# A change to a kernel

A Trainium2 kernel in raw Bass. Each change is traced through the code before it is run; then its result is given, and at the end why.

## The inputs

From the reference program:

~~~python
D_MODEL = 1024
BATCH = 1
SEQ = 1024
DEPTH = 1
DEC_BATCH = 8
DEC_SEQ = 8
PAST_LEN = 8192
PAGE_SIZE = 128
D_MIX = D_MODEL
POOL_WIDTH = D_MIX // 2
POOL_WINDOWS = (2, 4, 8, 16)
N_POOL_GROUPS = len(POOL_WINDOWS)
POOL_GROUP = POOL_WIDTH // N_POOL_GROUPS
POOL_BUF = max(POOL_WINDOWS) - 1
GLA_WIDTH = D_MIX - POOL_WIDTH
GLA_HEADS = 4
GLA_HEAD_V = GLA_WIDTH // GLA_HEADS
GLA_HEAD_K = GLA_HEAD_V // 2
GLA_KEY = GLA_HEADS * GLA_HEAD_K
GLA_GATE_RANK = 16
GLA_GATE_NORM = 16.0
GLA_CHUNK = 64
IN_SIZES = (POOL_WIDTH, GLA_KEY, GLA_KEY, GLA_WIDTH, GLA_GATE_RANK, GLA_WIDTH)
D_IN = sum(IN_SIZES)
D_FF = 2816
N_ADA = 9
EPS = 1e-6
kernel_name = "hymba_pool_gla_macaron_adaln_step"
_drawn_inputs = setup_inputs
def setup_inputs(seed: int = 0) -> dict:
    key = jax.random.key(seed)
    ks = jax.random.split(key, 24)
    def nrm(k, shape, scale=1.0):
        return jax.random.normal(k, shape, jnp.float32) * scale
    return {
        "x_prompt": nrm(ks[0], (BATCH, SEQ, D_MODEL)),
        "x_sample": nrm(ks[1], (DEC_BATCH, DEC_SEQ, D_MODEL)),
        "state_pool": nrm(ks[2], (DEPTH, DEC_BATCH, POOL_BUF, POOL_WIDTH)),
        "state_gla": nrm(ks[3], (DEPTH, DEC_BATCH, GLA_HEADS, GLA_HEAD_K, GLA_HEAD_V), 0.5),
        "c_prompt": nrm(ks[4], (BATCH, D_MODEL)),
        "c_sample": nrm(ks[5], (DEC_BATCH, D_MODEL)),
        "ln_ffn1": 1.0 + nrm(ks[6], (DEPTH, D_MODEL), 0.05),
        "ln_mix": 1.0 + nrm(ks[7], (DEPTH, D_MODEL), 0.05),
        "ln_ffn2": 1.0 + nrm(ks[8], (DEPTH, D_MODEL), 0.05),
        "w_ada": nrm(ks[9], (DEPTH, D_MODEL, N_ADA * D_MODEL), 0.5 * D_MODEL ** -0.5),
        "b_ada": nrm(ks[10], (DEPTH, N_ADA * D_MODEL), 0.01),
        "w_ffn1_up": nrm(ks[11], (DEPTH, D_MODEL, 2 * D_FF), D_MODEL ** -0.5),
        "w_ffn1_down": nrm(ks[12], (DEPTH, D_FF, D_MODEL), D_FF ** -0.5),
        "w_in": nrm(ks[13], (DEPTH, D_MODEL, D_IN), D_MODEL ** -0.5),
        "w_gk2": nrm(ks[14], (DEPTH, GLA_GATE_RANK, GLA_KEY), GLA_GATE_RANK ** -0.5),
        "b_gk2": nrm(ks[15], (DEPTH, GLA_KEY), 0.1),
        "w_pool": nrm(ks[16], (DEPTH, N_POOL_GROUPS, POOL_GROUP, POOL_GROUP), POOL_GROUP ** -0.5),
        "pool_scale": 1.0 + nrm(ks[17], (DEPTH, POOL_WIDTH), 0.1),
        "gla_norm": 1.0 + nrm(ks[18], (DEPTH, GLA_HEAD_V), 0.05),
        "w_out": nrm(ks[19], (DEPTH, D_MIX, D_MODEL), D_MIX ** -0.5),
        "w_ffn2_up": nrm(ks[20], (DEPTH, D_MODEL, 2 * D_FF), D_MODEL ** -0.5),
        "w_ffn2_down": nrm(ks[21], (DEPTH, D_FF, D_MODEL), D_FF ** -0.5),
        "ln_final": 1.0 + nrm(ks[22], (D_MODEL,), 0.05),
    }
def setup_inputs(seed=0):
    import zlib
    import numpy as np
    out = dict(_drawn_inputs(seed))
    spreads = {}
    factors = {'ln_ffn1': 5.772, 'ln_ffn2': 8.0, 'pool_scale': 9.245, 'gla_norm': 25.813}
    for name, (base, spread) in spreads.items():
        noise = np.random.default_rng([zlib.crc32(name.encode()), seed]).standard_normal(out[name].shape)
        drawn = base * np.exp(spread * noise) if base else spread * noise
        out[name] = __import__('jax').numpy.asarray(drawn.astype(out[name].dtype))
    for name, factor in factors.items():
        out[name] = (out[name] * factor).astype(out[name].dtype)
    return out
~~~

## The kernel

This version passes the check below. Parts that the changes do not touch are left out, as marked.

~~~python
from contextlib import ExitStack
import numpy as np
import concourse.bass as bass
from concourse import mybir
F32 = mybir.dt.float32
F32R = mybir.dt.float32r
U32 = mybir.dt.uint32
ALU = mybir.AluOpType
ACT = mybir.ActivationFunctionType
P = 128
D = 1024
KT = D // P
SEQ = 1024
NSEQ, TSEQ = 8, 8
NS = NSEQ * TSEQ
TOK = SEQ + NS
F = 2816
NF = F // P
FB = 2
NB = NF // FB
CH0 = (0, 384, 768)
CHN = (384, 384, 320)
NC = 3
CMAX = 384
LASTP = CHN[2] - NS
HEADS, DK, DV = 4, 64, 128
GC = 64
PW = (2, 4, 8, 16)
HALO = 15
EW = HALO + LASTP + NSEQ * (HALO + TSEQ)
SB = HALO + LASTP
SW = HALO + TSEQ
EPS = 1e-6
NADA = 9
AU = 512
NAU = NADA * D // AU
AU_FIRST = NAU - NB
V_U, V_Q, V_K, V_V, V_GLR, V_OG = 0, 512, 768, 1024, 1536, 1552
PROJ = ([("glr", 0, V_GLR)] + [("k", j, V_K + P * j) for j in range(2)] + [("q", j, V_Q + P * j) for j in range(2)]
        + [("v", j, V_V + P * j) for j in range(4)] + [("og", j, V_OG + P * j) for j in range(4)]
        + [("u", j, V_U + P * j) for j in range(4)])
NPROJ = len(PROJ)
WSTART = 5
UNITS = []
# ... lines 45 to 49 left out
NU = len(UNITS)
_w = [[("p", _c, 3), ("p", _c, 4)] + [("w", _c - 1, _k) for _k in range(7)] for _c in range(NC)]
_p = [("p", 0, _u) for _u in range(9)]
NORMS = {4: (1, _p[:4], _p[4], _p[5:]), 5: (2, _w[1][:4], _w[1][4], _w[1][5:]), 6: (0, _w[2][:4], _w[2][4], _w[2][5:]),
         7: (1, [("p", 2, 5), ("p", 2, 6)], ("p", 2, 7), [("p", 2, _u) for _u in range(8, 12)])}
LAST_NORM = (4, 5, 7)
CORE = {10: "K0", 11: "U0", 12: "O0 K1", 13: "U1 Q0", 14: "O1 K2", 15: "U2 Q1", 16: "O2"}
IDX = {(kind, j): i for i, (kind, j, _) in enumerate(PROJ)}
RING = 3
W_F1, W_MIX, W_F2 = 0, NB * 6, NB * 6 + NU
NWS = 3
NX = 9
LATE = (0, 3, 6, KT)
PAIRS = (3, 3, 2)
R_BADA, R_LN1, R_LNM, R_LN2, R_BGK, R_PS, R_GN, R_END = 0, 72, 80, 88, 96, 98, 102, 103
C_ID, C_RM, C_RATIO, C_CM, C_SM, C_SEQ, C_SEL, C_END = 0, 128, 576, 636, 700, 764, 772, 782
# ... lines 66 to 79 left out
    def __init__(self, eng, sem):
        self.eng, self.sem, self.n, self.base, self.start = eng, sem, 0, None, 0
    def loop(self, i, per):
        self.base, self.start, self.per = i * per, self.n, per
    def end_loop(self, trips):
        assert self.n - self.start == self.per, (self.n - self.start, self.per)
        self.n = self.start + self.per * trips
        self.base = None
    def __call__(self, ins):
        self.n += 1
        ins.then_inc(self.sem, 1)
        self.eng.wait_ge(self.sem, self.n if self.base is None else self.base + self.n)
def program(nc, i, o):
    es = ExitStack()
    def sem(name):
        return es.enter_context(nc.semaphore(name))
    def sb(name, shape, dt=F32, ctx=es):
        return ctx.enter_context(nc.sbuf_tensor(name, shape, dt))
    with es:
# ... lines 99 to 104 left out
        tmp = sb("tmp", [P, 8 * CMAX])
        cst = sb("cst", [P, C_END])
        ones = sb("ones", [P, P])
        vec = sb("vec", [P, R_END + 1])
        ada = sb("ada", [P, NADA * KT, 9])
        coef = sb("coef", [P, 3, KT, 9])
        def tb(k):
            return tmp[:, k * CMAX:(k + 1) * CMAX]
        with ExitStack() as ffn:
# ... lines 114 to 131 left out
        with ExitStack() as mix:
# ... lines 133 to 137 left out
            og = sb("og", [P, 4, CMAX], F32, mix)
            E = sb("E", [P, 4, EW], F32, mix)
            attS = sb("attS", [P, 4, P], F32, mix)
            S = sb("S", [P, 3, 2, DV], F32, mix)
# ... lines 142 to 146 left out
            TA = sb("TA", [P, EW], F32, mix)
            TB = sb("TB", [P, EW], F32, mix)
# ... lines 149 to 156 left out
        ps = [es.enter_context(nc.psum_tensor(f"bank{b}", [P, 512], F32)) for b in range(8)]
# ... lines 158 to 165 left out
        s_whi = sem("weight_high"); s_wsp = sem("weight_split")
        s_up = [sem("up_done1"), sem("up_done2")]; s_down = [sem("down_done1"), sem("down_done2")]
        s_silu = [sem("silu1"), sem("silu2")]; s_a = [sem("act_product1"), sem("act_product2")]
        s_ahi = [sem("act_high1"), sem("act_high2")]; s_act = [sem("act_split1"), sem("act_split2")]
        s_xacc = [sem("residual1"), sem("residual2")]
        n_sq = sem("norm_square"); n_add = sem("norm_added"); n_ss = sem("norm_sum")
        n_y = sem("norm_rsqrt"); n_v = sem("norm_rsqrt_refined"); n_yk = sem("norm_scaled"); n_hi = sem("norm_high"); n_lo = sem("norm_split")
        s_dve = sem("dve_step"); s_acts = sem("act_step"); s_pool = sem("pool_step")
        m_ld = sem("mix_inputs_loaded"); m_unit = sem("mix_unit_done"); m_ev = sem("proj_copied")
        m_gk = sem("gate_logits"); m_gkr = sem("gate_logits_read")
        m_pa = sem("prep_by_act"); m_pd = sem("prep_by_dve")
        m_vt = sem("v_turned"); m_vc = sem("v_copied")
        m_buf = sem("pool_buffers_turned"); m_bufc = sem("pool_buffers_copied")
# ... lines 179 to 183 left out
        g_ss = sem("gla_sum"); g_y = sem("gla_rsqrt"); g_w = sem("gla_scaled"); g_f = sem("gla_gated"); g_hi = sem("gla_high"); g_lo = sem("gla_split")
# ... lines 185 to 190 left out
        def sample_rows(g):
            return E[:, g, SB:SB + NSEQ * SW].rearrange("p (s w) -> p s w", w=SW)
        def sample_u(g):
            return sample_rows(g)[:, :, HALO:SW]
        def seqs(ap):
            return ap.rearrange("p (s t) -> p s t", t=TSEQ)
        def norm_bank(q):
            return ps[7] if q >= 3 else ps[4 + q]
        def x_rows(t):
            if t < 3:
                return xin[:, t, :]
            return ws[:, t - 3, :] if t < 6 else tmp[:, D * (t - 6):D * (t - 5)]
        def square(q, k):
            return tb((6 if q < 3 else 0) + k % 2)
        def cols(w, c0):
            return w[:, c0:c0 + P].rearrange("(k p) n -> p k n", p=P)
        def unit_of(u, first):
            return (u % FB, u // FB) if first else divmod(u, NC)
        def ada_unit(u):
            return i["w_ada"][:, AU * u:AU * (u + 1)].rearrange("(k p) n -> p k n", p=P)
# ... lines 211 to 218 left out
            def load_w(n, slot, src):
                if not isinstance(n, int) or n >= NWS:
                    sp.wait_ge(s_wsp, n - NWS + 1)
                sp.dma_start(ws[:, slot, :].rearrange("p (k n) -> p k n", n=P) if len(src.shape) == 3 else ws[:, slot, :],
                             src).then_inc(s_ws[slot], 16)
            def load_ada(n, slot, src):
                if not isinstance(n, int) or n >= 2:
                    sp.wait_ge(s_apc, n - 1)
                sp.dma_start(aws[:, slot, :], src).then_inc(s_aw[slot], 16)
# ... lines 228 to 291 left out
        def _(pe):
            def split_product(out, w_hi, w_lo, x_hi, x_lo, depth):
                for k in range(depth):
                    for a, (l, r) in enumerate(((w_hi, x_hi), (w_hi, x_lo), (w_lo, x_hi))):
                        mm = pe.matmul(out, l(k), r(k), start=(k == 0 and a == 0), stop=(k == depth - 1 and a == 2))
                return mm
            def ada_rows(bank, k, w):
                q = k % 4
                return pe.matmul(bank[32 * q:32 * q + 32, :], csT[:, k, :], w, start=(k < 4), stop=(k >= 4))
            def ada_piece(n, k, slot):
                pe.wait_ge(s_aw[slot], n * 64 + 16 * (k // 2 + 1))
                ada_rows(ps[7], k, aws[:, slot, :]).then_inc(s_apc, 1)
            def ada_select(bank):
                for a in range(4):
                    mm = pe.matmul(bank[:, 10 * a:10 * a + 10], aev[:, P * a:P * (a + 1)], cst[:, C_SEL:C_SEL + 10],
                                   start=True, stop=True)
                mm.then_inc(s_asel, 1)
            def ones_sum(q, n):
                pe.wait_ge(n_add, KT * (q + 1))
                if q >= 4:
                    pe.wait_ge(n_v, q)
                pe.matmul(norm_bank(q)[:, 0:n], ones[:, :], tb(2)[:, 0:n], start=True, stop=True).then_inc(n_ss, 1)
# ... lines 314 to 360 left out
            def final_turn(t):
                w = P if t < 8 else NS
                if t >= 2:
                    pe.wait_ge(s_fo, t - 1)
                else:
                    pe.wait_ge(s_a[1], 6 * NB)
                pe.wait_ge(s_xacc[1], 24 * (NB - 1) + KT * (t // 3 + 1))
                for k in range(KT):
                    mm = pe.transpose(ps[2 * (t % 2) + k // 4][0:w, P * (k % 4):P * (k % 4 + 1)], xT[:, k, P * t:P * t + w], ident)
                mm.then_inc(s_ft, 1)
# ... lines 371 to 410 left out
            def unit(g):
                kind, c, u = UNITS[g]
                pe.wait_ge(s_wsp, W_MIX + g + 1)
                if g >= RING:
                    before, cb, ub = UNITS[g - RING]
                    if before == "p":
                        pe.wait_ge(m_ev, NPROJ * cb + ub + 1)
                    else:
                        pe.wait_ge(m_x, KT * cb + ub + 1)
                s, sl = g % 2, slice(CH0[c], CH0[c] + CHN[c])
                split_product(ps[g % RING][:, 0:CHN[c]], lambda k: mwh[:, s, P * k:P * (k + 1)], lambda k: mwl[:, s, P * k:P * (k + 1)],
                              lambda k: hh[:, k, sl], lambda k: hl[:, k, sl], KT).then_inc(m_unit, 1)
            def turn_v(c, h):
                pe.wait_ge(m_ev, NPROJ * c + IDX["v", h] + 1)
                v = 4 * c + h
                if v >= 2:
                    pe.wait_ge(m_vc, v - 1)
                if h < 2:
                    pe.wait_ge(m_gkr, 2 * (c + 1))
                for t in range(PAIRS[c] + (c == 2)):
                    w = NS if c == 2 and t == 2 else P
                    mm = pe.transpose(ps[5 + h % 2][0:w, P * t:P * (t + 1)], vtmp[:, P * t:P * t + w], ident)
                mm.then_inc(m_vt, 1)
            def keys_scores(c, p):
                t = 3 * c + p
                w = NS if t == 8 else P
                cs = slice(P * p, P * p + w)
                if p == 0:
                    pe.wait_ge(m_pd, 4 * (c + 1))
                if t:
                    pe.wait_ge(g_s, 2 * t)
                for j in range(2):
                    pe.transpose(ps[3 + j][0:w, 3 * P:4 * P], bs[:, j, cs], ident)
                for h in range(HEADS):
                    r = slice(DK * (h % 2), DK * (h % 2) + DK)
                    for a in range(w // GC):
                        cc = slice(P * p + GC * a, P * p + GC * (a + 1))
                        mm = pe.matmul(ps[3 + h % 2][GC * a:GC * (a + 1), GC * (h // 2):GC * (h // 2 + 1)],
                                       ks[r, h // 2, cc], qs[r, h // 2, cc], start=True, stop=True)
                mm.then_inc(g_at, 1)
            def update(c, p):
                t = 3 * c + p
                pe.wait_ge(g_am, t + 1)
                pe.wait_ge(m_vc, 4 * (c + 1))
                for a in range(2):
                    for h in range(HEADS):
                        mm = pe.matmul(ps[3 + a][DK * (h % 2):DK * (h % 2) + DK, P * (1 + h // 2):P * (2 + h // 2)],
                                       kdT[GC * a:GC * (a + 1), DK * h:DK * (h + 1)],
                                       vs[GC * a:GC * (a + 1), p, DV * h:DV * (h + 1)], start=True, stop=True)
                    mm.then_inc(g_u, 1)
            def output(c, p):
                t = 3 * c + p
                w = NS if t == 8 else P
                pe.wait_ge(g_am, t + 1)
                pe.wait_ge(m_vc, 4 * (c + 1))
                if t:
                    pe.wait_ge(g_w, t)
                if t < 8:
                    pe.wait_ge(g_s, 2 * t + 1)
                if t == 0:
                    pe.wait_ge(m_init, 2)
                for h in range(HEADS):
                    r = slice(DK * (h % 2), DK * (h % 2) + DK)
                    ob = ps[5 + h % 2][:, P * (h // 2):P * (h // 2) + w]
# ... lines 475 to 479 left out
                    else:
                        for s in range(NSEQ):
                            mm = pe.matmul(ob[:, TSEQ * s:TSEQ * (s + 1)], S0[r, h // 2, s, :],
                                           qs[r, h // 2, P * p + TSEQ * s:P * p + TSEQ * (s + 1)], start=False, stop=(s == NSEQ - 1))
                mm.then_inc(g_o, 1)
            def square_sum(c, p):
                t = 3 * c + p
                w = NS if t == 8 else P
                pe.wait_ge(g_sq, t + 1)
                pe.wait_ge(n_v, LAST_NORM[c] + 1)
                if t:
                    pe.wait_ge(g_w, t)
                if c == 2:
                    pe.wait_ge(m_bufc, 1)
                pe.matmul(ps[7][:, 0:4 * w], ones[:, :], tmp[:, 0:4 * w], start=True, stop=True).then_inc(g_ss, 1)
            def after(c, g):
                n = CHN[c]
                if g == 0:
                    square_sum(c, 2)
                if g < 2:
                    pe.wait_ge(g_am, 3 * c + 3)
                    pe.wait_ge(g_s, 2 * min(3 * c + 3, 8))
                else:
                    pe.wait_ge(m_zs, 4 * c + g - 1)
                pe.wait_ge(m_p, 4 * c + g + 1)
                np_ = n if c < 2 else LASTP
                mm = pe.matmul(ps[3 + g % 2][:, 0:np_], wp[:, g, :], E[:, g, HALO:HALO + np_], start=True, stop=True)
                if c == 2:
                    mm = pe.matmul(ps[3 + g % 2][:, np_:n], wp[:, g, :], sample_u(g), start=True, stop=True)
                mm.then_inc(m_z, 1)
                if c == 2 and g == 2:
                    pe.wait_ge(g_w, 9)
                    pe.wait_ge(m_win, 12)
                    pe.wait_ge(m_ev, NPROJ * NC)
                    for k in range(4):
                        mm = pe.transpose(ps[5][0:HALO, P * k:P * (k + 1)], halo[:, k, :], ident)
                    mm.then_inc(m_ut, 1)
                    for k in range(4):
                        mm = pe.transpose(ps[6][0:NS, P * k:P * (k + 1)], vtmp[:, NS * k:NS * (k + 1)], ident)
                    mm.then_inc(m_ut, 1)
            def sample_update(s):
                pe.wait_ge(g_kx, s + 1)
                if s >= 2:
                    pe.wait_ge(g_s0, s - 1)
                else:
                    pe.wait_ge(m_zs, 12)
                for h in range(HEADS):
                    mm = pe.matmul(ps[3 + s % 2][DK * (h % 2):DK * (h % 2) + DK, P * (h // 2):P * (h // 2 + 1)],
                                   kx[:, 256 * (s % 2) + DK * h:256 * (s % 2) + DK * (h + 1)],
                                   vs[0:NS, 2, DV * h:DV * (h + 1)], start=True, stop=True)
                mm.then_inc(g_su, 1)
            for g, (kind, c, u) in enumerate(UNITS):
                if kind == "p" and u == 0:
                    pe.wait_ge(n_lo, KT * (3 + c + 1))
                if kind == "w" and u == 0:
                    if c == 2:
                        for k in range(4):
                            after(2, k)
                    pe.wait_ge(m_zs, 4 * (c + 1))
                    pe.wait_ge(g_lo, c + 1)
                unit(g)
                for q, (nc_, _, s_sum, _) in NORMS.items():
                    if s_sum == (kind, c, u):
                        if q in (5, 6):
                            pe.wait_ge(g_w, 3 * (q - 4))
                        ones_sum(q, CHN[nc_])
                if kind == "w":
                    if c == 2 and u < NSEQ // 2:
                        sample_update(2 * u)
                        sample_update(2 * u + 1)
                    continue
                if c and u < 4:
                    after(c - 1, u)
                if u == 3:
                    if c == 0:
                        pe.wait_ge(m_ld, 16 * 5)
                    else:
                        pe.wait_ge(g_w, 3 * c)
                    pe.wait_ge(m_ev, NPROJ * c + 1)
                    for j in range(2):
                        pe.matmul(ps[5 + j][:, 0:CHN[c]], wg[:, P * j:P * (j + 1)], glr[0:16, 0:CHN[c]],
                                  start=True, stop=True).then_inc(m_gk, 1)
                if 6 <= u < 10:
                    turn_v(c, u - 6)
                if c == 2 and u == 11:
                    pe.wait_ge(n_v, 8)
                    for k in range(4):
                        mm = pe.transpose(ps[7][:, 120 * k:120 * (k + 1)], rows[0:120, P * k:P * (k + 1)],
# ... lines 568 to 588 left out
        def _(act):
            step = Steps(act, s_acts)
            def split_hi(n, slot, dst):
                if isinstance(n, int):
                    act.wait_ge(s_ws[slot], 16 * (n // NWS + 1))
                else:
                    act.wait_ge(s_ws[slot], n[0] * 32 + 16 * (n[1] // NWS + 1))
                act.activation(dst, ws[:, slot, :], ACT.Copy).then_inc(s_whi, 1)
            def norm_squares(q, c, k_from=0, k_to=KT):
                n = CHN[c]
                for k in range(k_from, k_to):
                    if k >= 2 or 0 < q < 3:
                        act.wait_ge(n_add, KT * q + k - 1)
                    elif q:
                        act.wait_ge(n_lo, KT * q)
                    act.activation(square(q, k)[:, 0:n], xT[:, k, CH0[c]:CH0[c] + n], ACT.Square).then_inc(n_sq, 1)
            def norm_rsqrt(q, c):
                n = CHN[c]
                act.wait_ge(n_ss, q + 1)
                if 0 < q < 3:
                    act.wait_ge(n_v, q)
                act.activation(tb(1)[:, 0:n], norm_bank(q)[:, 0:n], ACT.Sqrt, scale=1.0 / D, bias=EPS).then_inc(n_y, 1)
            def norm_high(q, c, k_from, k_to):
                n = CHN[c]
                sh = ada[:, (0, 3 * KT, 6 * KT)[q // 3]:(KT, 4 * KT, 7 * KT)[q // 3], :]
                m = n if c < 2 else LASTP
                for k in range(k_from, k_to):
                    act.wait_ge(n_yk, KT * q + k + 1)
                    ins = act.activation(hh[:, k, CH0[c]:CH0[c] + m], tb(3 + k % 2)[:, 0:m], ACT.Identity, bias=sh[:, k, 0:1])
                    if c == 2:
                        ins = act.activation(hh[:, k, SEQ:TOK], tb(3 + k % 2)[:, m:n], ACT.Copy)
                    ins.then_inc(n_hi, 1)
            def norm(q, c):
                norm_squares(q, c)
                norm_rsqrt(q, c)
                norm_high(q, c, 0, KT)
            def ffn(which, base, b, first, last):
                for u in range(3 * FB):
# ... lines 627 to 629 left out
                    if not (first and u == 0):
                        act.wait_ge(s_a[which], b * 6 + u)
                    act.activation(tb(6)[:, 0:n], ps[2 * (u % 2)][:, 0:n], ACT.Silu).then_inc(s_silu[which], 1)
                    act.wait_ge(s_a[which], b * 6 + (u + 1))
                    act.activation(ah[:, f, CH0[c]:CH0[c] + n], tb(7)[:, 0:n], ACT.Copy).then_inc(s_ahi[which], 1)
                    if u == 0:
                        if not first:
# ... lines 637 to 680 left out
            def core_squares(c, p):
                t = 3 * c + p
                w = NS if t == 8 else P
                act.wait_ge(g_o, t + 1)
                if p == 0:
                    act.wait_ge(n_lo, KT * (LAST_NORM[c] + 1))
                else:
                    act.wait_ge(g_ss, t)
                for a in range(2):
                    ins = act.activation(tmp[:, 2 * w * a:2 * w * (a + 1)].rearrange("p (j n) -> p j n", j=2),
                                         ps[5 + a][:, 0:2 * P].rearrange("p (j n) -> p j n", j=2)[:, :, 0:w], ACT.Square)
                ins.then_inc(g_sq, 1)
            def core_rsqrt(c, p):
                t = 3 * c + p
                w = NS if t == 8 else P
                act.wait_ge(g_ss, t + 1)
                if t:
                    act.wait_ge(g_w, t)
                act.activation(tmp[:, 1024:1024 + 4 * w], ps[7][:, 0:4 * w], ACT.Sqrt, scale=1.0 / DV, bias=EPS).then_inc(g_y, 1)
            def after(c, g):
                sl = slice(CH0[c], CH0[c] + CHN[c])
                act.wait_ge(m_z, 4 * c + g + 1)
                act.activation(hh[:, g, sl], ps[3 + g % 2][:, 0:CHN[c]], ACT.Copy, scale=vec[:, R_PS + g:R_PS + g + 1]).then_inc(m_zh, 1)
                if g == 0:
                    core_rsqrt(c, 2)
                if g == 2:
                    act.wait_ge(g_f, 3 * c + 3)
                    act.activation(hh[:, 4:8, sl], og[:, :, 0:CHN[c]], ACT.Copy).then_inc(g_hi, 1)
            for g, (kind, c, u) in enumerate(UNITS):
                if (kind, c, u) == ("w", 2, 0):
# ... lines 711 to 722 left out
                if kind == "p":
                    name, j, _ = PROJ[u]
                    bank = ps[g % RING]
                    if name == "glr":
                        if c:
                            act.wait_ge(m_vt, 4 * c)
                        act.activation(glr[0:16, 0:n], bank[0:16, 0:n], ACT.Copy).then_inc(m_ev, 1)
                    elif name == "k":
                        act.activation(ks[:, j, 0:n], bank[:, 0:n], ACT.Copy).then_inc(m_ev, 1)
                    elif name == "q":
                        act.activation(qs[:, j, 0:n], bank[:, 0:n], ACT.Copy).then_inc(m_ev, 1)
                    elif name == "v":
                        if j == 0:
                            act.wait_ge(m_gk, 2 * (c + 1))
                        else:
                            act.wait_ge(m_vt, 4 * c + j)
                        act.activation(vtmp[:, 0:n], bank[:, 0:n], ACT.Copy).then_inc(m_ev, 1)
                    elif name == "u":
                        m = n if c < 2 else LASTP
# ... lines 742 to 744 left out
                        if c == 2:
                            act.activation(sample_u(j), seqs(bank[:, m:n]), ACT.Copy)
                            act.wait_ge(m_vt, 4 * (c + 1))
                            ins = act.activation(vtmp[:, NS * j:NS * (j + 1)], bank[:, m:n], ACT.Copy)
                        ins.then_inc(m_ev, 1)
                    else:
                        if c:
                            act.wait_ge(g_lo, c)
                        act.activation(og[:, j, 0:n], bank[:, 0:n], ACT.Silu).then_inc(m_ev, 1)
                for q, (nc_, s_sq, s_sum, s_hi) in NORMS.items():
                    if (kind, c, u) in s_sq:
                        k, per = s_sq.index((kind, c, u)), KT // len(s_sq)
                        if k == 0:
# ... lines 758 to 761 left out
                            if q in (5, 6):
                                act.wait_ge(g_f, 3 * (q - 4))
                        norm_squares(q, nc_, per * k, per * (k + 1))
                    if (kind, c, u) == s_sum:
# ... lines 766 to 773 left out
                if u == 4:
# ... lines 775 to 778 left out
                    step(act.activation(t1[:, :, 0:n], t1[:, :, 0:n], ACT.Exp, scale=-1.0))
                    act.activation(t1[:, :, 0:n], t1[:, :, 0:n], ACT.Ln, bias=1.0).then_inc(m_pa, 1)
                if u == 5:
                    act.wait_ge(m_pd, 4 * c + 1)
                    act.activation(t1[:, :, 0:n], bs[:, :, 0:n], ACT.Exp, scale=1.0 / 16).then_inc(m_pa, 1)
                if u == 6:
                    act.wait_ge(m_pd, 4 * c + 2)
                    act.activation(t1[:, :, 0:n], bs[:, :, 0:n], ACT.Exp, scale=-1.0 / 16)
                    act.activation(dec[:, :, :], bl[:, :, :], ACT.Exp, scale=1.0 / 16).then_inc(m_pa, 1)
                if u == 7:
                    act.wait_ge(m_pd, 4 * c + 3)
# ... lines 790 to 808 left out
        def _(gp):
            gp.memset(csT[:, :, :], 0.0).then_inc(s_cs, 1)
            gp.memset(ones[:, :], 1.0).then_inc(s_ones, 1)
            def norm(q, c):
                n = CHN[c]
                if q:
                    gp.wait_ge(n_ss, q)
                for k in range(KT):
                    gp.wait_ge(n_sq, KT * q + k + 1)
                    if k == 0:
                        gp.tensor_copy(tb(2)[:, 0:n], square(q, 0)[:, 0:n]).then_inc(n_add, 1)
                    else:
                        gp.wait_ge(n_add, KT * q + k)
                        gp.tensor_tensor(tb(2)[:, 0:n], tb(2)[:, 0:n], square(q, k)[:, 0:n], ALU.add).then_inc(n_add, 1)
            for q in range(4):
                norm(q, q % 3)
# ... lines 825 to 831 left out
            for c in range(NC):
# ... lines 833 to 835 left out
                W = HALO + m if c < 2 else EW
                if c == 2:
                    gp.wait_ge(m_bufc, 1)
                for g in range(4):
                    gp.wait_ge(m_ev, NPROJ * c + IDX["u", g] + 1)
                    step(gp.tensor_copy(E[:, g, 0:HALO], halo[:, g, :]))
                    step(gp.tensor_copy(halo[:, g, :], E[:, g, m:m + HALO]))
# ... lines 843 to 858 left out
        def _(dve):
            step = Steps(dve, s_dve)
            def norm_coef(q, scale_vec, row):
                step(dve.scalar_tensor_tensor(out=coef[:, q, :, :], in0=ada[:, scale_vec * KT:(scale_vec + 1) * KT, :], scalar=1.0,
                                              in1=vec[:, row:row + KT].unsqueeze(2).broadcast_to([P, KT, 9]), op0=ALU.add, op1=ALU.mult))
            def half_gain(v):
                a = ada[:, v * KT:(v + 1) * KT, :]
                step(dve.tensor_scalar(a, a, 0.5, None, ALU.mult))
            def split_lo(n, slot, dst, high):
                dve.wait_ge(s_whi, n + 1)
                dve.tensor_tensor(dst, ws[:, slot, :], high.bitcast(F32), ALU.subtract).then_inc(s_wsp, 1)
            def norm(q, c, part):
                n = CHN[c]
                m = n if c < 2 else LASTP
                k0 = (0, 3 * KT, 6 * KT)[q // 3]
                sh, co = ada[:, k0:k0 + KT, :], coef[:, q // 3, :, :]
                v, t3, R = tb(3)[:, 0:n], tb(4)[:, 0:n], tb(5)[:, 0:n]
                if part == 0:
                    norm_factor(q, n, v, t3, R)
                    return
                def scaled(k):
                    yb = tb(3 + k % 2)
                    ins = dve.scalar_tensor_tensor(out=yb[:, 0:m], in0=xT[:, k, CH0[c]:CH0[c] + m], scalar=co[:, k, 0:1],
                                                   in1=R[:, 0:m], op0=ALU.mult, op1=ALU.mult)
                    if c == 2:
                        step(dve.tensor_tensor(yb[:, m:n], xT[:, k, SEQ:TOK], R[:, m:n], ALU.mult))
                        step(dve.tensor_tensor(seqs(yb[:, m:n]), seqs(yb[:, m:n]),
                                               co[:, k, 1:9].unsqueeze(2).broadcast_to([P, NSEQ, TSEQ]), ALU.mult))
                        ins = dve.tensor_tensor(seqs(yb[:, m:n]), seqs(yb[:, m:n]),
                                                sh[:, k, 1:9].unsqueeze(2).broadcast_to([P, NSEQ, TSEQ]), ALU.add)
                    ins.then_inc(n_yk, 1)
                if part == 1:
                    scaled(0)
                    return
                k = part - 2
                if k + 1 < KT:
                    if k:
                        dve.wait_ge(n_lo, KT * q + k)
                    scaled(k + 1)
                yb = tb(3 + k % 2)
                dve.wait_ge(n_hi, KT * q + k + 1)
                ins = dve.scalar_tensor_tensor(out=hl[:, k, CH0[c]:CH0[c] + m], in0=yb[:, 0:m], scalar=sh[:, k, 0:1],
                                               in1=hh[:, k, CH0[c]:CH0[c] + m].bitcast(F32), op0=ALU.add, op1=ALU.subtract)
                if c == 2:
                    ins = dve.tensor_tensor(hl[:, k, SEQ:TOK], yb[:, m:n], hh[:, k, SEQ:TOK].bitcast(F32), ALU.subtract)
                ins.then_inc(n_lo, 1)
            def norm_all(q, c):
                for part in range(10):
                    norm(q, c, part)
            def norm_factor(q, n, v, t3, R):
                dve.wait_ge(n_y, q + 1)
                if q:
                    dve.wait_ge(n_lo, KT * q)
                y = tb(1)[:, 0:n]
                step(dve.reciprocal(y, y))
                dve.tensor_scalar(v, norm_bank(q)[:, 0:n], 1.0 / D, EPS, ALU.mult, ALU.add)
                step(dve.tensor_tensor(t3, y, y, ALU.mult))
                step(dve.scalar_tensor_tensor(out=t3, in0=t3, scalar=-0.5, in1=v, op0=ALU.mult, op1=ALU.mult))
                dve.scalar_tensor_tensor(out=R, in0=t3, scalar=1.5, in1=y, op0=ALU.add, op1=ALU.mult).then_inc(n_v, 1)
                dve.wait_ge(n_v, q + 1)
            def add_residual(bank, k, c, gain, done):
                m = CHN[c] if c < 2 else LASTP
                xs = xT[:, k, CH0[c]:CH0[c] + m]
                ins = dve.scalar_tensor_tensor(out=xs, in0=bank[:, 0:m], scalar=ada[:, gain + k, 0:1], in1=xs, op0=ALU.mult, op1=ALU.add)
                if c == 2:
                    t = tb(7)[:, NS * (k % 2):NS * (k % 2 + 1)]
                    step(dve.tensor_tensor(seqs(t), seqs(bank[:, m:m + NS]),
                                           ada[:, gain + k, 1:9].unsqueeze(2).broadcast_to([P, NSEQ, TSEQ]), ALU.mult))
                    ins = dve.tensor_tensor(xT[:, k, SEQ:TOK], xT[:, k, SEQ:TOK], t, ALU.add)
                ins.then_inc(done, 1)
            def ada_sums(bank):
                dve.tensor_copy(aev[:, :], bank[:, :]).then_inc(s_aevc, 1)
            def ada_store(n, bank):
                dve.wait_ge(s_asel, n + 1)
                dve.tensor_tensor(ada[:, bass.ds(n * 4, 4), :], bank[:, 0:40].rearrange("p (a s) -> p a s", s=10)[:, :, 0:9],
                                  vec[:, bass.ds(n * 4, 4)].unsqueeze(2).broadcast_to([P, 4, 9]), ALU.add).then_inc(s_ada, 1)
            def ffn(which, base, b, gain, first, last, adas):
                if not first:
                    dve.wait_ge(s_xacc[which], b * 24)
                for u in range(3 * FB):
# ... lines 939 to 941 left out
                    if not (first and u == 0):
                        dve.wait_ge(s_act[which], b * 6 + u)
                    dve.tensor_tensor(tb(7)[:, 0:n], tb(6)[:, 0:n], ps[2 * (u % 2) + 1][:, 0:n], ALU.mult).then_inc(s_a[which], 1)
                    dve.wait_ge(s_ahi[which], b * 6 + (u + 1))
                    dve.tensor_tensor(al[:, f, CH0[c]:CH0[c] + n], tb(7)[:, 0:n], ah[:, f, CH0[c]:CH0[c] + n].bitcast(F32),
# ... lines 947 to 997 left out
            def ffn_all(which, base, gain, adas):
                ffn(which, base, 0, gain, True, False, adas)
                for_samples = (NB - 2)
                with dve.Fori(1, NB - 1) as b:
                    step.loop(b - 1, KT)
                    ffn(which, base, b, gain, False, False, adas)
                step.end_loop(for_samples)
                ffn(which, base, NB - 1, gain, False, True, adas)
            def keys_scores(c, p):
                t = 3 * c + p
                w = NS if t == 8 else P
                dve.wait_ge(g_at, t + 1)
                if t:
                    dve.wait_ge(g_u, 2 * t)
                    dve.wait_ge(g_o, t)
                dve.wait_ge(m_init, 2)
                for j in range(2):
                    ins = dve.tensor_copy(kdT[0:w, P * j:P * (j + 1)], ps[3 + j][0:w, 3 * P:4 * P])
                ins.then_inc(g_kd, 1)
                if t == 8:
                    step(dve.memset(attS[0:NS, :, 0:NS], 0.0))
                mask = C_SM if t == 8 else C_CM
                for a in range(w // GC):
                    r = slice(GC * a, GC * (a + 1))
                    for h2 in range(2):
                        ins = dve.copy_predicated(attS[r, h2:4:2, r],
                                                  cst[r, mask:mask + GC].bitcast(U32).unsqueeze(1).broadcast_to([GC, 2, GC]),
                                                  ps[3 + h2][r, 0:2 * GC].rearrange("p (j n) -> p j n", j=2))
                ins.then_inc(g_am, 1)
            def states(c, p):
                for a in range(2):
                    g = 2 * (3 * c + p) + a
                    dve.wait_ge(g_u, g + 1)
                    if g:
                        dve.wait_ge(g_s, g)
                    if g >= 2:
                        dve.wait_ge(g_o, g // 2)
                    for j in range(2):
                        ins = dve.scalar_tensor_tensor(out=S[:, (g + 1) % 3, j, :], in0=S[:, g % 3, j, :],
                                                       scalar=dec[:, j, 2 * p + a:2 * p + a + 1],
                                                       in1=ps[3 + a][:, P * (1 + j):P * (2 + j)], op0=ALU.mult, op1=ALU.add)
                    ins.then_inc(g_s, 1)
            def gated(c, p):
                t = 3 * c + p
                w = NS if t == 8 else P
                dve.wait_ge(g_y, t + 1)
                if t:
                    dve.wait_ge(g_f, t)
                q4 = 4 * w
                V, Y, T3, R = (tmp[:, b:b + q4] for b in (1536, 1024, 2048, 2560))
                step(dve.reciprocal(Y, Y))
                dve.tensor_scalar(V, ps[7][:, 0:q4], 1.0 / DV, EPS, ALU.mult, ALU.add)
                step(dve.tensor_tensor(T3, Y, Y, ALU.mult))
                step(dve.scalar_tensor_tensor(out=T3, in0=T3, scalar=-0.5, in1=V, op0=ALU.mult, op1=ALU.mult))
                step(dve.scalar_tensor_tensor(out=R, in0=T3, scalar=1.5, in1=Y, op0=ALU.add, op1=ALU.mult))
                def half(b, h2):
                    return tmp[:, b + 2 * w * h2:b + 2 * w * (h2 + 1)].rearrange("p (j n) -> p j n", j=2)
                for h2 in range(2):
                    ins = dve.scalar_tensor_tensor(out=half(1536, h2), in0=ps[5 + h2][:, 0:2 * P].rearrange("p (j n) -> p j n", j=2)[:, :, 0:w],
                                                   scalar=vec[:, R_GN:R_GN + 1], in1=half(2560, h2), op0=ALU.mult, op1=ALU.mult)
                ins.then_inc(g_w, 1)
                dve.wait_ge(g_w, t + 1)
                dve.wait_ge(m_ev, NPROJ * c + IDX["og", 3] + 1)
                for h2 in range(2):
                    gate = og[:, h2:4:2, P * p:P * p + w]
                    ins = dve.tensor_tensor(gate, half(1536, h2), gate, ALU.mult)
                ins.then_inc(g_f, 1)
            def pooled(c, g):
                m = CHN[c] if c < 2 else LASTP
                dve.wait_ge(m_win, 4 * c + g + 1)
                W = HALO + m if c < 2 else EW
                T = (TA, TB)[g % 2]
                dve.scalar_tensor_tensor(out=E[:, g, HALO:W], in0=T[:, HALO:W], scalar=1.0 / PW[g], in1=E[:, g, HALO:W],
                                         op0=ALU.mult, op1=ALU.subtract).then_inc(m_p, 1)
            def after(c, g):
                sl = slice(CH0[c], CH0[c] + CHN[c])
                if g == 0:
                    pooled(c, 3)
                dve.wait_ge(m_zh, 4 * c + g + 1)
                dve.scalar_tensor_tensor(out=hl[:, g, sl], in0=ps[3 + g % 2][:, 0:CHN[c]], scalar=vec[:, R_PS + g:R_PS + g + 1],
                                         in1=hh[:, g, sl].bitcast(F32), op0=ALU.mult, op1=ALU.subtract).then_inc(m_zs, 1)
                if g == 1:
                    gated(c, 2)
                if g == 2:
                    dve.wait_ge(g_hi, c + 1)
                    dve.tensor_tensor(hl[:, 4:8, sl], og[:, :, 0:CHN[c]], hh[:, 4:8, sl].bitcast(F32), ALU.subtract).then_inc(g_lo, 1)
                if c == 2 and g == 3:
                    dve.wait_ge(m_ut, 1)
                    dve.tensor_copy(rows[0:HALO, :], ps[5][0:HALO, :]).then_inc(m_uc, 1)
                    dve.wait_ge(m_ut, 2)
                    dve.tensor_copy(rows[NS:2 * NS, :], ps[6][0:NS, :]).then_inc(m_uc, 1)
                    sample_keys(0)
                    sample_keys(1)
            def sample_keys(s):
                if s >= 2:
                    dve.wait_ge(g_su, s - 1)
                dve.tensor_scalar(kx[:, 256 * (s % 2):256 * (s % 2 + 1)], kdT[0:NS, :],
                                  cst[0:NS, C_SEQ + s:C_SEQ + s + 1], None, ALU.mult).then_inc(g_kx, 1)
            def sample_state(s):
                dve.wait_ge(g_su, s + 1)
                for j in range(2):
                    ins = dve.scalar_tensor_tensor(out=S0[:, j, s, :], in0=S0[:, j, s, :], scalar=dec[:, j, 4 + s:5 + s],
                                                   in1=ps[3 + s % 2][:, P * j:P * (j + 1)], op0=ALU.mult, op1=ALU.add)
                ins.then_inc(g_s0, 1)
# ... lines 1102 to 1132 left out
            for g, (kind, c, u) in enumerate(UNITS):
# ... lines 1134 to 1156 left out
                if kind == "p":
# ... lines 1158 to 1162 left out
                    def chunks(tensor, a):
                        if a == 0:
                            return tensor[:, :, 0:m].rearrange("p j (c t) -> p j c t", t=GC)
                        return tensor[:, :, m:n].rearrange("p j (c t) -> p j c t", t=TSEQ)
# ... lines 1167 to 1186 left out
                    if u == 5:
                        dve.wait_ge(m_pa, 4 * c + 2)
                        dve.wait_ge(m_ev, NPROJ * c + IDX["q", 1] + 1)
                        dve.scalar_tensor_tensor(out=qs[:, :, 0:n], in0=qs[:, :, 0:n], scalar=DK ** -0.5, in1=t1[:, :, 0:n],
                                                 op0=ALU.mult, op1=ALU.mult).then_inc(m_pd, 1)
# ... lines 1192 to 1211 left out
                        ins.then_inc(m_vc, 1)
                    for stage in CORE.get(u, "").split():
                        if stage[0] == "K":
                            keys_scores(c, int(stage[1]))
                        elif stage[0] == "U" and 3 * c + int(stage[1]) < 8:
                            states(c, int(stage[1]))
                        elif stage[0] == "Q":
                            gated(c, int(stage[1]))
                    if c == 2 and u == 11:
                        dve.wait_ge(m_buf, 1)
                        dve.wait_ge(m_z, 8)
                        for gg in range(4):
                            ins = dve.tensor_copy(sample_rows(gg)[:, :, 0:HALO],
                                                  ps[7][:, 120 * gg:120 * (gg + 1)].rearrange("p (s r) -> p s r", r=HALO))
# ... lines 1226 to 1232 left out
_INS = ("x_prompt", "x_sample", "state_pool", "state_gla", "c_prompt", "c_sample", "ln_ffn1", "ln_mix", "ln_ffn2", "w_ada", "b_ada",
        "w_ffn1_up", "w_ffn1_down", "w_in", "w_gk2", "b_gk2", "w_pool", "pool_scale", "gla_norm", "w_out", "w_ffn2_up",
        "w_ffn2_down", "ln_final")
_LAYER = ("w_ada", "w_ffn1_up", "w_ffn1_down", "w_in", "w_gk2", "w_pool", "w_out", "w_ffn2_up", "w_ffn2_down")
_OUTS = (("y_p", (1, SEQ, D)), ("y_s", (NSEQ, TSEQ, D)), ("pool_p", (1, 1, HALO, 512)), ("gla_p", (1, 1, HEADS, DK, DV)),
         ("pool_s", (1, NSEQ, HALO, 512)), ("gla_s", (1, NSEQ, HEADS, DK, DV)))
def kernel(**inputs):
# ... lines 1240 to 1243 left out
    for name in _INS + ("const",):
# ... lines 1245 to 1248 left out
        i[name] = nc.dram_tensor(f"in_{name}", a.shape, F32, kind="ExternalInput").ap()
    for name, shape in _OUTS:
        o[name] = nc.dram_tensor(f"out_{name}", shape, F32, kind="ExternalOutput").ap()
# ... lines 1252 to 1255 left out
~~~

## The check

Each version is built for the chip and then run in the instruction-level simulator with its race detector on. The run must end, and the outputs must be finite and agree with the reference within bounds. A version can fail by a data race, a semaphore race, a deadlock, NaN or inf, wrong values, a read of memory that it has not written, or a refusal by the build. The simulator fills memory that was never written with NaN and refuses most reads of bytes that still belong to an earlier tile.

## Change 1, to the kernel above

~~~diff
--- before.py
+++ after.py
@@ -465,6 +465,7 @@
                 pe.wait_ge(m_vc, 4 * (c + 1))
                 if t:
                     pe.wait_ge(g_w, t)
+                    pe.wait_ge(g_sq, t)
                 if t < 8:
                     pe.wait_ge(g_s, 2 * t + 1)
                 if t == 0:
@@ -488,7 +489,7 @@
                 pe.wait_ge(g_sq, t + 1)
                 pe.wait_ge(n_v, LAST_NORM[c] + 1)
                 if t:
-                    pe.wait_ge(g_w, t)
+                    pe.wait_ge(g_f, t)
                 if c == 2:
                     pe.wait_ge(m_bufc, 1)
                 pe.matmul(ps[7][:, 0:4 * w], ones[:, :], tmp[:, 0:4 * w], start=True, stop=True).then_inc(g_ss, 1)
@@ -509,6 +510,7 @@
                 mm.then_inc(m_z, 1)
                 if c == 2 and g == 2:
                     pe.wait_ge(g_w, 9)
+                    pe.wait_ge(g_sq, 9)
                     pe.wait_ge(m_win, 12)
                     pe.wait_ge(m_ev, NPROJ * NC)
                     for k in range(4):
@@ -541,7 +543,7 @@
                 for q, (nc_, _, s_sum, _) in NORMS.items():
                     if s_sum == (kind, c, u):
                         if q in (5, 6):
-                            pe.wait_ge(g_w, 3 * (q - 4))
+                            pe.wait_ge(g_f, 3 * (q - 4))
                         ones_sum(q, CHN[nc_])
                 if kind == "w":
                     if c == 2 and u < NSEQ // 2:
@@ -555,6 +557,7 @@
                         pe.wait_ge(m_ld, 16 * 5)
                     else:
                         pe.wait_ge(g_w, 3 * c)
+                        pe.wait_ge(g_sq, 3 * c)
                     pe.wait_ge(m_ev, NPROJ * c + 1)
                     for j in range(2):
                         pe.matmul(ps[5 + j][:, 0:CHN[c]], wg[:, P * j:P * (j + 1)], glr[0:16, 0:CHN[c]],
@@ -607,7 +610,8 @@
                 act.wait_ge(n_ss, q + 1)
                 if 0 < q < 3:
                     act.wait_ge(n_v, q)
-                act.activation(tb(1)[:, 0:n], norm_bank(q)[:, 0:n], ACT.Sqrt, scale=1.0 / D, bias=EPS).then_inc(n_y, 1)
+                step(act.activation(tb(0)[:, 0:n], norm_bank(q)[:, 0:n], ACT.Ln, scale=1.0 / D, bias=EPS))
+                act.activation(tb(1)[:, 0:n], tb(0)[:, 0:n], ACT.Exp, scale=-0.5).then_inc(n_y, 1)
             def norm_high(q, c, k_from, k_to):
                 n = CHN[c]
                 sh = ada[:, (0, 3 * KT, 6 * KT)[q // 3]:(KT, 4 * KT, 7 * KT)[q // 3], :]
@@ -695,8 +699,10 @@
                 w = NS if t == 8 else P
                 act.wait_ge(g_ss, t + 1)
                 if t:
-                    act.wait_ge(g_w, t)
-                act.activation(tmp[:, 1024:1024 + 4 * w], ps[7][:, 0:4 * w], ACT.Sqrt, scale=1.0 / DV, bias=EPS).then_inc(g_y, 1)
+                    act.wait_ge(g_y, t)
+                    act.wait_ge(g_f, t)
+                step(act.activation(tmp[:, 512:512 + 4 * w], ps[7][:, 0:4 * w], ACT.Ln, scale=1.0 / DV, bias=EPS))
+                act.activation(tmp[:, 1024:1024 + 4 * w], tmp[:, 512:512 + 4 * w], ACT.Exp, scale=-0.5).then_inc(g_y, 1)
             def after(c, g):
                 sl = slice(CH0[c], CH0[c] + CHN[c])
                 act.wait_ge(m_z, 4 * c + g + 1)
@@ -906,12 +912,12 @@
                 for part in range(10):
                     norm(q, c, part)
             def norm_factor(q, n, v, t3, R):
-                dve.wait_ge(n_y, q + 1)
+                dve.wait_ge(n_ss, q + 1)
                 if q:
                     dve.wait_ge(n_lo, KT * q)
                 y = tb(1)[:, 0:n]
-                step(dve.reciprocal(y, y))
                 dve.tensor_scalar(v, norm_bank(q)[:, 0:n], 1.0 / D, EPS, ALU.mult, ALU.add)
+                dve.wait_ge(n_y, q + 1)
                 step(dve.tensor_tensor(t3, y, y, ALU.mult))
                 step(dve.scalar_tensor_tensor(out=t3, in0=t3, scalar=-0.5, in1=v, op0=ALU.mult, op1=ALU.mult))
                 dve.scalar_tensor_tensor(out=R, in0=t3, scalar=1.5, in1=y, op0=ALU.add, op1=ALU.mult).then_inc(n_v, 1)
@@ -1040,27 +1046,32 @@
             def gated(c, p):
                 t = 3 * c + p
                 w = NS if t == 8 else P
-                dve.wait_ge(g_y, t + 1)
+                dve.wait_ge(g_o, t + 1)
+                dve.wait_ge(m_ev, NPROJ * c + IDX["og", 3] + 1)
+                for h2 in range(2):
+                    gate = og[:, h2:4:2, P * p:P * p + w]
+                    ins = dve.scalar_tensor_tensor(out=gate, in0=ps[5 + h2][:, 0:2 * P].rearrange("p (j n) -> p j n", j=2)[:, :, 0:w],
+                                                   scalar=vec[:, R_GN:R_GN + 1], in1=gate, op0=ALU.mult, op1=ALU.mult)
+                ins.then_inc(g_w, 1)
+            def normed(c, p):
+                t = 3 * c + p
+                w = NS if t == 8 else P
+                dve.wait_ge(g_ss, t + 1)
                 if t:
                     dve.wait_ge(g_f, t)
+                if p == 0:
+                    dve.wait_ge(n_lo, KT * (LAST_NORM[c] + 1))
                 q4 = 4 * w
                 V, Y, T3, R = (tmp[:, b:b + q4] for b in (1536, 1024, 2048, 2560))
-                step(dve.reciprocal(Y, Y))
                 dve.tensor_scalar(V, ps[7][:, 0:q4], 1.0 / DV, EPS, ALU.mult, ALU.add)
+                dve.wait_ge(g_y, t + 1)
                 step(dve.tensor_tensor(T3, Y, Y, ALU.mult))
                 step(dve.scalar_tensor_tensor(out=T3, in0=T3, scalar=-0.5, in1=V, op0=ALU.mult, op1=ALU.mult))
                 step(dve.scalar_tensor_tensor(out=R, in0=T3, scalar=1.5, in1=Y, op0=ALU.add, op1=ALU.mult))
-                def half(b, h2):
-                    return tmp[:, b + 2 * w * h2:b + 2 * w * (h2 + 1)].rearrange("p (j n) -> p j n", j=2)
-                for h2 in range(2):
-                    ins = dve.scalar_tensor_tensor(out=half(1536, h2), in0=ps[5 + h2][:, 0:2 * P].rearrange("p (j n) -> p j n", j=2)[:, :, 0:w],
-                                                   scalar=vec[:, R_GN:R_GN + 1], in1=half(2560, h2), op0=ALU.mult, op1=ALU.mult)
-                ins.then_inc(g_w, 1)
                 dve.wait_ge(g_w, t + 1)
-                dve.wait_ge(m_ev, NPROJ * c + IDX["og", 3] + 1)
                 for h2 in range(2):
                     gate = og[:, h2:4:2, P * p:P * p + w]
-                    ins = dve.tensor_tensor(gate, half(1536, h2), gate, ALU.mult)
+                    ins = dve.tensor_tensor(gate, R[:, 2 * w * h2:2 * w * (h2 + 1)].rearrange("p (j n) -> p j n", j=2), gate, ALU.mult)
                 ins.then_inc(g_f, 1)
             def pooled(c, g):
                 m = CHN[c] if c < 2 else LASTP
@@ -1077,7 +1088,7 @@
                 dve.scalar_tensor_tensor(out=hl[:, g, sl], in0=ps[3 + g % 2][:, 0:CHN[c]], scalar=vec[:, R_PS + g:R_PS + g + 1],
                                          in1=hh[:, g, sl].bitcast(F32), op0=ALU.mult, op1=ALU.subtract).then_inc(m_zs, 1)
                 if g == 1:
-                    gated(c, 2)
+                    normed(c, 2)
                 if g == 2:
                     dve.wait_ge(g_hi, c + 1)
                     dve.tensor_tensor(hl[:, 4:8, sl], og[:, :, 0:CHN[c]], hh[:, 4:8, sl].bitcast(F32), ALU.subtract).then_inc(g_lo, 1)
@@ -1215,8 +1226,10 @@
                             keys_scores(c, int(stage[1]))
                         elif stage[0] == "U" and 3 * c + int(stage[1]) < 8:
                             states(c, int(stage[1]))
+                        elif stage[0] == "O":
+                            gated(c, int(stage[1]))
                         elif stage[0] == "Q":
-                            gated(c, int(stage[1]))
+                            normed(c, int(stage[1]))
                     if c == 2 and u == 11:
                         dve.wait_ge(m_buf, 1)
                         dve.wait_ge(m_z, 8)
~~~

### Trace

1. Hunks, in the diff's order.
- PE `output`: adds `g_sq >= t`; banks ps[5], ps[6].
- PE `square_sum`: `g_w >= t` becomes `g_f >= t`; ps[7].
- PE `after(2,2)`: adds `g_sq >= 9` before the transposes into ps[5], ps[6].
- PE norms q=5,6: `g_w` becomes `g_f` before `ones_sum` into ps[7].
- PE u==3: adds `g_sq >= 3c` before the gate matmuls into ps[5+j].
- ACT `norm_rsqrt`: Sqrt becomes Ln into tb(0), then Exp into tb(1); reads `norm_bank(q)`; `s_acts`, `n_y`.
- ACT `core_rsqrt`: waits `g_y >= t` and `g_f >= t`; Ln of ps[7] into tmp[512:512+4w], Exp into tmp[1024:]; `g_y` on the Exp.
- DVE `norm_factor`: first wait becomes `n_ss`; reciprocal removed; the `n_y` wait moves below the read of `norm_bank(q)`.
- DVE `gated` is split. New `gated` reads ps[5+h2] after `g_o`, writes `og`, increments `g_w`. `normed` reads ps[7] after `g_ss`, increments `g_f`.
- DVE `after` g==1 calls `normed(c, 2)`; stage "O" calls `gated`, stage "Q" calls `normed`.

2. Who reads the norm bank after `ones_sum`? PE: `pe.matmul(norm_bank(q)[:, 0:n], ...).then_inc(n_ss, 1)`. ACT: `act.wait_ge(n_ss, q + 1)`, then the Ln of `norm_bank(q)[:, 0:n]`. DVE before the change: `dve.wait_ge(n_y, q + 1)`, then the read of the bank. `n_y` was raised by the Sqrt that read the bank, so the DVE read came after the ACT read. After the change DVE waits `n_ss >= q + 1`, and `n_lo >= KT*q` if q, then issues `dve.tensor_scalar(v, norm_bank(q)[:, 0:n], ...)`. `dve.wait_ge(n_y, q + 1)` now stands below that read.

3. Trips of step 2.
- q=0: bank ps[4], columns 0..384, 128 partitions. ACT needs `n_ss >= 1`. DVE needs `n_ss >= 1` and nothing else. One increment releases both.
- q=1: bank ps[5]. ACT needs `n_ss >= 2` and `n_v >= 1`. DVE needs `n_ss >= 2` and `n_lo >= 8`. `n_lo >= 8` follows ACT's `n_hi` of norm 0, which precedes ACT's Ln of norm 1 and so says nothing about it.
- q=7: bank ps[7], n=320, `n_ss >= 8`, `n_lo >= 56`: same picture.

Does any printed wait put the DVE read after the Ln, or the Ln after the DVE read? The Ln increments `s_acts` through `step`, and only ACT waits on it in `Steps.__call__`. The DVE read carries no increment at all. The call sites of `norm_all` on DVE are left out; inside `norm_factor` no such wait exists. The Trainium skill, "PSUM — Partial Sum Buffer", states that two engines on one bank and quadrant at once raise a collision, and that a ScalarE read against a VectorE read counts. This is an unordered ACT read and DVE read of ps[4], already in norm 0.

4. ps[5] and ps[6] after `output`. ACT `core_squares`: `act.wait_ge(g_o, t + 1)`, then Square of `ps[5 + a][:, 0:2 * P]`. New DVE `gated`: `dve.wait_ge(g_o, t + 1)` and `m_ev >= NPROJ*c + IDX["og",3] + 1`, then a read of `ps[5 + h2][:, 0:2 * P]`. NPROJ = 1+2+2+4+4+4 = 17 and IDX["og",3] = 12, so t=0 needs `g_o >= 1`, `m_ev >= 13`; t=8 needs `g_o >= 9`, `m_ev >= 47`. The old read sat behind `g_y`, which follows `g_ss`, which follows `g_sq`. The new read has no wait on `g_sq`. The `m_ev` value covers an earlier ACT instruction at best; where ACT calls `core_squares` is left out. For p=1 (u=14) and p=2 (u=16) the `m_ev` wait is long met, leaving a second read-against-read conflict on the same banks and columns.

5. ps[7] after `square_sum`. ACT `core_rsqrt`: `g_ss >= t+1`, then Ln of `ps[7][:, 0:4 * w]`. DVE `normed`: `g_ss >= t+1`, `g_f >= t`, for p=0 `n_lo`, then `tensor_scalar(V, ps[7][:, 0:q4], ...)` ahead of `dve.wait_ge(g_y, t + 1)`. At t=0 both read columns 0..512; at t=8 columns 0..256. Third conflict of the same kind, for p=0 and p=1.

6. Overwrites of the banks by PE. Since `g_w` no longer implies the ACT squares, `output(t)` waits `g_w >= t` and `g_sq >= t`, which covers both readers of t-1. The same pair stands at u==3 (value 3c) and in `after(2,2)` (value 9). `square_sum(t)` waits `g_f >= t`; `g_f` follows `g_y` and the V read through the `step` waits in `normed`, so ps[7] is free. `turn_v` waits `m_gkr`, which follows the gate matmuls. These close.

7. New scratch tb(0), columns 0..384. `square(q, k)` uses tb(6), tb(7) for q<3 and tb(0), tb(1) for q>=3. The Ln waits `n_ss >= q+1`, and `ones_sum` waited `n_add >= KT*(q+1)`, so GpSimd has finished reading the squares. The Exp reads tb(0) behind `step`. The next squares into tb(0) wait `n_lo >= KT*q` for q>=3, which follows `n_y` of q-1. Closed by those waits.

8. New scratch tmp[512:1024]. It overlaps tb(1) (384..768) and tb(2) (768..1152). The old code wrote tmp[0:512] and tmp[1024:1536] there under `n_lo >= KT*(LAST_NORM[c]+1)` in `core_squares` p==0, and the Ln follows it through `g_ss`. Later norms q=5,6 wait `g_f >= 3(q-4)` on ACT. Between trips, `g_y >= t` covers the earlier Exp and `g_f >= t` the DVE reads of Y. No overlap survives.

9. Deadlock? DVE order per chunk from CORE: O0 (u12), Q0 (u13), O1, Q1, O2 (u16), then `normed(c,2)` in `after(c,1)`. `square_sum(c,2)` in PE's `after(c,0)` needs `g_f >= 3c+2`, given by Q1 at u15. PE u==3 of chunk c needs `g_sq >= 3c`, already implied by `square_sum(c-1,2)` at u=0. `square_sum(c,1)` needs `g_f >= 3c+1` from Q0, which needs only `g_ss`, `g_y` of 3c+1; PE's CORE dispatch is left out. `g_w` and `g_f` each still reach 9. The extra `step` calls on ACT lie in `norm_rsqrt` and `core_rsqrt`, outside the printed `ffn` body. The printed lines show no cycle.

10. Values and operands. exp(-0.5·ln v) = v^-0.5, the same y as reciprocal of Sqrt, and the refinement y(1.5 - 0.5·v·y²) is unchanged. v >= EPS keeps Ln finite. The gate becomes o·gn·og·R with the same h2/j head layout. New `gated` takes one PSUM input and one SBUF input, which is legal for VectorE. Its in-place write of `og` follows the Silu through `m_ev`, and `normed` rereads it after `g_w >= t+1`. No allocation grows.

11. Weighing. Arithmetic, scratch reuse and PE overwrites hold. Three places leave ScalarE and VectorE reading one PSUM bank with no order between them, each released by the same increment. The first met is norm 0 on ps[4]: the Ln in `norm_rsqrt` against the `tensor_scalar` in `norm_factor`; steps 4 and 5 follow later. The remaining doubt is whether the race detector reports a conflict between two reads; the Trainium skill does not say. The forecast is a failure by PSUM bank conflict.

Verdict before the run: it fails with a data race (chance of passing: 17 in 100).

### Result

The version failed with a data race.

~~~text
PsumBankConflict: PSUM bank conflict (core 0): DVE READ(bank4) and the earlier Activation READ(bank4) both use PSUM bank 4, partitions 0-31, and nothing orders them: the earlier instruction is Activation instruction #19 and engine DVE is only synchronized with Activation instructions through #18.
Prior Instruction I-6408 : ACT Activation wait:S[norm_sum]>=1 out=[dt.float32@tmp_set:[[3072, 128], [1, 384]]] in=[dt.float32@bank4_set:[[512, 128], [1, 384]], 0.000001, 0.0009765625, 0] func=ActivationFunctionType.Ln  update:S[act_step]++1
Current Instruction I-8032 : DVE TensorScalarPtr wait:S[norm_sum]>=1 out=[dt.float32@tmp_set+1152:[[3072, 128], [1, 384]]] in=[dt.float32@bank4_set:[[512, 128], [1, 384]], 0.0009765625, 0.000001] op0=AluOpType.mult reverse0=False op1=AluOpType.add reverse1=False apply_transpose=False is_tensor_scalar_addr=False is_scalar_tensor_tensor=False is_tensor_tensor_scan=False negate_second_output=False 
~~~

## Trying a fix

Step 3 found it: with n_ss >= 1, DVE's I-8032 reads bank4 unordered against Activation #19, the Ln I-6408. A repair must put each DVE read behind the ACT read. Steps 4 and 5 name the same slip in `gated` and `normed`; both are mended too.

~~~diff
--- before.py
+++ after.py
@@ -913,10 +913,9 @@
                     norm(q, c, part)
             def norm_factor(q, n, v, t3, R):
-                dve.wait_ge(n_ss, q + 1)
+                dve.wait_ge(n_y, q + 1)
                 if q:
                     dve.wait_ge(n_lo, KT * q)
                 y = tb(1)[:, 0:n]
                 dve.tensor_scalar(v, norm_bank(q)[:, 0:n], 1.0 / D, EPS, ALU.mult, ALU.add)
-                dve.wait_ge(n_y, q + 1)
                 step(dve.tensor_tensor(t3, y, y, ALU.mult))
                 step(dve.scalar_tensor_tensor(out=t3, in0=t3, scalar=-0.5, in1=v, op0=ALU.mult, op1=ALU.mult))
@@ -1048,4 +1047,5 @@
                 w = NS if t == 8 else P
                 dve.wait_ge(g_o, t + 1)
+                dve.wait_ge(g_sq, t + 1)
                 dve.wait_ge(m_ev, NPROJ * c + IDX["og", 3] + 1)
                 for h2 in range(2):
@@ -1057,5 +1057,5 @@
                 t = 3 * c + p
                 w = NS if t == 8 else P
-                dve.wait_ge(g_ss, t + 1)
+                dve.wait_ge(g_y, t + 1)
                 if t:
                     dve.wait_ge(g_f, t)
@@ -1065,5 +1065,4 @@
                 V, Y, T3, R = (tmp[:, b:b + q4] for b in (1536, 1024, 2048, 2560))
                 dve.tensor_scalar(V, ps[7][:, 0:q4], 1.0 / DV, EPS, ALU.mult, ALU.add)
-                dve.wait_ge(g_y, t + 1)
                 step(dve.tensor_tensor(T3, Y, Y, ALU.mult))
                 step(dve.scalar_tensor_tensor(out=T3, in0=T3, scalar=-0.5, in1=V, op0=ALU.mult, op1=ALU.mult))
~~~

Each Exp that raises `n_y` or `g_y` follows its Ln through `step`, and `g_sq` follows both squares, so all three DVE reads come after the ACT reads. The new risk is a deadlock at O0, O1 or O2: `core_squares` is likely called at those units, needing for p > 0 `g_ss >= t`, which Q0 and Q1 feed earlier. The next `g_sq` increment waits for `g_w`. Left-out call sites are the main doubt. Chance of passing: 85 in 100.

The patched version passed the check.

The run confirms that the patched version is free of the reported race and that no deadlock arose at O0, O1 or O2, the forecast's guess at left-out lines; it was not run on a chip. The `n_y` and `g_y` waits cure the fault but add more order than needed: they give up the overlap of the two `tensor_scalar` reads with the Exps. "A repair must put each DVE read behind the ACT read" is too strong: the reverse order would also serve. `square_sum` on PE raises `g_ss`, and Q0 stands behind the count that O2 needs, through `g_f >= 3c+1`; the `g_f` of Q1 is first needed by `square_sum(c, 2)`. No run tested a hunk alone.

## Why change 1 failed

The deciding rule is in the Trainium skill, "PSUM — Partial Sum Buffer": two engines on one bank and quadrant collide, read against read included. Where the two reads overlap in time, a trn2 chip ends the run with status 1004 and the readers mostly get wrong data.

Before the change, `dve.wait_ge(n_y, q + 1)` stood above the VectorE read, and the Sqrt that raised `n_y` was itself the bank's ScalarE reader.

The trace in hindsight. Steps 2 and 3 decided it. Two details are false, neither deciding. Step 3 gives n=320 for q=7, but `NORMS[7]` names chunk 1, so n = `CHN[1]` = 384. Step 9 says Q0 needs only `g_ss` and `g_y`, but `normed(c, 0)` also waits on `n_lo`, on `g_w >= 3c+1` and, for c > 0, on `g_f >= 3c`. Step 3's claim at q=1 that `n_hi` of norm 0 precedes the Ln of norm 1 rests on ACT's call order, which is not printed. The result settles the doubt of step 11: the race detector does report two reads of one bank by different engines. The conflicts of steps 4 and 5 were never reported by a run; the patched version orders both, so its pass does not show them separately. Steps 4 and 9 rested partly on left-out lines (the ACT call of `core_squares`, PE's CORE dispatch) and said so, as step 3 did of the DVE norm call sites.

To carry over. When a change moves or swaps a wait ahead of a ScalarE or VectorE read of PSUM, list every engine that reads or writes that bank and quadrant after the same producer increment. Two accesses by different engines, two reads included, need an order between them, by one semaphore or by a chain of waits; a shared wait on the matmul gives none.
